# A change to a kernel

A Trainium2 kernel in raw Bass. Each change is traced through the code before it is run; then its result is given, and at the end why.

## The inputs

From the reference program:

~~~python
D_MODEL = 1024
BATCH = 1
SEQ = 256
DEPTH = 2
DEC_BATCH = 8
DEC_SEQ = 4
PAST_LEN = 2048
PAGE_SIZE = 128
N_MIXERS = 2
N_A_LAYERS = (DEPTH + 1) // 2
N_B_LAYERS = DEPTH // 2
D_RNN = D_MODEL
N_RG_BLOCKS = 16
RG_BLOCK = D_RNN // N_RG_BLOCKS
RG_CONV_W = 4
RG_C = 8.0
D_CONV = D_MODEL
CONF_CONV_W = 31
N_KEYS = 128
N_EXPERTS = N_KEYS * N_KEYS
N_RHEADS = 8
D_KEY = 256
D_HALF = D_KEY // 2
TOPK = 16
EXPERT_BLOCK = 128
EPS = 1e-6
kernel_name = 'hawk_conformer_peer_hybrid_step'
~~~

The reference program's inputs, by name, type and shape:

~~~text
x_prompt: float32 [1, 256, 1024]
x_sample: float32 [8, 4, 1024]
state_rglru_h: float32 [1, 8, 1024]
state_rglru_conv: float32 [1, 8, 3, 1024]
state_conformer_conv: float32 [1, 8, 30, 1024]
norm_mix: float32 [2, 1024]
norm_ffn: float32 [2, 1024]
norm_final: float32 [1024]
rg_w_in: float32 [1, 1024, 2048]
rg_conv_w: float32 [1, 4, 1024]
rg_conv_b: float32 [1, 1024]
rg_w_a: float32 [1, 16, 64, 64]
rg_b_a: float32 [1, 1024]
rg_w_i: float32 [1, 16, 64, 64]
rg_b_i: float32 [1, 1024]
rg_lambda: float32 [1, 1024]
rg_w_out: float32 [1, 1024, 1024]
cf_w_pw1: float32 [1, 1024, 2048]
cf_b_pw1: float32 [1, 2048]
cf_dw_w: float32 [1, 31, 1024]
cf_dw_b: float32 [1, 1024]
cf_ln_g: float32 [1, 1024]
cf_ln_b: float32 [1, 1024]
cf_w_pw2: float32 [1, 1024, 1024]
cf_b_pw2: float32 [1, 1024]
peer_w_q: float32 [2, 1024, 2048]
peer_sub_keys: float32 [2, 8, 2, 128, 128]
peer_u: float32 [2, 16384, 1024]
peer_v: float32 [2, 16384, 1024]
~~~

## The kernel

This version passes the check below. Parts that the changes do not touch are left out, as marked.

~~~python
from contextlib import ExitStack
import concourse.bass as bass
from concourse import mybir
ALU = mybir.AluOpType
ACT = mybir.ActivationFunctionType
AX_X = mybir.AxisListType.X
F32 = mybir.dt.float32
F32R = mybir.dt.float32r
BF16 = mybir.dt.bfloat16
U32 = mybir.dt.uint32
P = 128
D = 1024
CH = D // P
TP = 256
NSEQ, SL = 8, 4
TS = NSEQ * SL
T = TP + TS
RG_W, CF_W = 4, 31
SIDE_TAPS = 14
HEADS, KEYS, TOPK = 8, 128, 16
GROUPS = 2 * HEADS
PICKS = HEADS * TOPK
EPS = 1e-6
RG_C = 8.0
LOWEST = -3.0e38
DEPTH = 2
SLOTS = 4
LEAD = 3
HT = 64
HS = 36
BLOCKS = ((0, HS), (HS, HT), (HT, HT + HS), (HT + HS, 2 * HT))
IN0, IN_N = 0, 16
# ... lines 33 to 35 left out
STREAM_V = ((104, 1), (136, 3), (232, 1), (264, 1))
# ... lines 37 to 51 left out
LAYER = layer_slabs()
SLABS = len(LAYER)
TOTAL = DEPTH * SLABS
PASSES = 5
PASS_HALF = (0, 1, 0, 1, 0)
PASS_ENDS = [max(r for r, s in enumerate(LAYER) if s[0] == "V" and s[3] == p) for p in range(PASSES)]
PASS_STARTS = [min(r for r, s in enumerate(LAYER) if s[0] == "V" and s[3] == p) for p in range(PASSES)]
V_AT = [r for r, s in enumerate(LAYER) if s[0] == "V"]
V_INDEX = {r: i for i, r in enumerate(V_AT)}
U_INDEX = {r: i for i, r in enumerate(r for r, s in enumerate(LAYER) if s[0] == "U")}
PAIRS = len(V_INDEX)
RAW = 6
POOL_END = 46
BY_POOL = [n % SLABS < POOL_END and not LEAD <= n % SLABS < Q0 + RAW + LEAD for n in range(TOTAL)]
GTOK = (12, 16, 12, 16)
GCH = [T // t for t in GTOK]
GATE0 = [sum(GCH[:b]) for b in range(4)]
GATES = sum(GCH)
ROUTED = 76
def gate_schedule():
    at = []
    for b in range(4):
        kind = [(s[0], s[2] // HT * 2 + (s[2] % HT >= HS)) if s[0] in "UV" else None for s in LAYER]
        made = max(r for r, k in enumerate(kind) if k == ("U", b))
        first = ROUTED if b == 0 else made + 1
        last = min(r for r, k in enumerate(kind) if k == ("V", b)) - 4
        if b == 1:
            first = min(r for r, k in enumerate(kind) if k == ("V", 0))
        room = [1.5 if LAYER[r][0] == "V" else 2.3 for r in range(first, last + 1)]
        total, done, r = sum(room), 0.0, first - 1
        for c in range(GCH[b]):
            while done <= total * c / GCH[b] and r < last:
                r += 1
                done += room[r - first]
            at.append(r)
    return at
ONEHOTS_AT = gate_schedule()
USE_IN, USE_Q, USE_U, USES = 0, 8, 8 + (Q_N - RAW) // 2, 8 + (Q_N - RAW) // 2 + 64
X_OUT, X_ALL = 8, 8 + 4 * PASSES
SUM_MIX, SUM_FFN, SUM_PIVOT, SUM_MEAN, SUM_VAR, SUM_FINAL = (0, 2), (1, 6), 3, 4, 5, 7
SQ_ACT = {0: 4, 1: 12, 2: 16, 5: 24, 6: 32, 7: 36}
SQ_DVE = {0: 4, 2: 5, 7: 6}
SRC_LRU, SRC_MIX, SRC_FFN, SRC_FINAL = 0, 2 * CH, (CH, 3 * CH), 4 * CH
PIVOT = 4
PUB_MIX, PUB_OUT, PUB_RAW, PUB_FFN = (0, 4), (1, 5), (2, 6), (3, 7)
READS = 2 * (CH - 1)
CF_STORES = 1 + CH
TERMS = 3
SCORED = 9
ADDED = 5
TURN_AT = (72, 74)
EXP_AT = (54, 67, 73)
PICKS_AT = (73, 75)
# ... lines 105 to 111 left out
NCOL = _n
EXT = TP + RG_W - 1 + NSEQ * (SL + RG_W - 1)
EXT_S = TP + RG_W - 1
ZEXT = TP + CF_W - 1 + NSEQ * (SL + CF_W - 1)
ZEXT_S = TP + CF_W - 1
ZROW = SL + CF_W - 1
def build(nc, x0, stream, cols_d, keys_d, blocks_d, cstate_d, y_d, h_d, rgc_d, cfp_d, cfs_d):
    with ExitStack() as ctx:
        def sb(name, shape, dt=F32):
            return ctx.enter_context(nc.sbuf_tensor(name, shape, dt))
        def sem(name):
            return ctx.enter_context(nc.semaphore(name))
        x = sb("x", [P, CH, T])
        act_hi = sb("act_hi", [P, CH, T], F32R)
        act_lo = sb("act_lo", [P, CH, T], F32R)
# ... lines 127 to 138 left out
        rstd = sb("rstd", [P, T])
# ... lines 140 to 145 left out
        flat = hidden[:, :, :].rearrange("p a t -> p (a t)")
        def view(base, lo, *dims):
            n = 1
            for d in dims:
                n *= d
            v = base[:, lo:lo + n]
            names = "abcd"[:len(dims)]
            if len(dims) > 1:
                v = v.rearrange(f"p ({' '.join(names)}) -> p {' '.join(names)}",
                                **dict(zip(names, dims)))
            return v
        CT = CH * T
# ... lines 158 to 164 left out
        z_ext = view(flat, 0, CH, ZEXT)
        wide_w = view(flat, CH * ZEXT, CH, SL, ZROW)
        CV0 = CH * ZEXT + CH * SL * ZROW
        cv = view(flat, CV0, CH, T)
        sq_cf = view(flat, CV0 + CT, CH, T)
        glu_gate = view(flat, CV0 + 2 * CT, 2, T)
        pivot = view(flat, CV0 + 2 * CT + 2 * T, T)
        mean = view(flat, CV0 + 2 * CT + 3 * T, T)
        var = view(flat, CV0 + 2 * CT + 4 * T, T)
        Q_SLOT, TOP_SLOT, SCORE_SLOT = 16, 44, 48
        q_t = view(flat, Q_SLOT * T, GROUPS, T)
        TOPS = (2 * GROUPS + 4) * TOPK
        scores = [view(flat, SCORE_SLOT * T + u * GROUPS * KEYS, (GROUPS, GROUPS, 4)[u], KEYS) for u in range(3)]
        top_v = [view(flat, TOP_SLOT * T + u * GROUPS * TOPK, (GROUPS, GROUPS, 4)[u], TOPK) for u in range(3)]
        top_i = [view(flat, TOP_SLOT * T + TOPS + u * GROUPS * TOPK, (GROUPS, GROUPS, 4)[u], TOPK).bitcast(U32)
                 for u in range(3)]
        A, B, C, E = 0, 2304, 4352, 6400
# ... lines 182 to 201 left out
        def onehot_views(b, buf):
            base, tok, n = 2 * (C, B)[buf], GTOK[b], BLOCKS[b][1] - BLOCKS[b][0]
            j = view(work_b, base, tok // 2, KEYS, 2)
            mask = view(work_b, base + tok * KEYS, tok // 2, n, 2)
            terms = [view(work_b, base + tok * (KEYS + (k + 1) * n), tok // 2, n, 2) for k in range(TERMS)]
            assert tok * (KEYS + (TERMS + 1) * n) <= 4096
            return j, mask, terms
        ps = ctx.enter_context(nc.psum_tensor("ps", [P, 8, 512], F32))
        LIN, NORM, GBANK, ACC = 0, 2, 2, 4
        SMP_BANK = 7
        def score_bank(u):
            return 2 + u % 5
        def out_bank(n):
            return (LIN, LIN + 1, ACC)[n % 3]
        def gate_bank(j):
            return (2, 3, 5, 6, 7)[j % 5]
        landed = [sem(f"landed_{k}") for k in range(SLOTS)]
        w_hi_ready = sem("w_hi_ready")
        lo_by_pool = sem("lo_by_pool")
        lo_by_dve = sem("lo_by_dve")
        slab_used = sem("slab_used")
        evacuated = [sem("evacuated_0"), sem("evacuated_1")]
# ... lines 224 to 228 left out
        x_updated = sem("x_updated")
# ... lines 230 to 235 left out
        src_ready = sem("src_ready")
        silu_ready = sem("silu_ready")
        act_hi_ready = sem("act_hi_ready")
        act_lo_ready = sem("act_lo_ready")
# ... lines 240 to 261 left out
        gated = sem("gated")
        g_hi_ready = sem("g_hi_ready")
        g_lo_ready = sem("g_lo_ready")
        step = sem("step")
        glu_ready = sem("glu_ready")
        wide_ready = sem("wide_ready")
        diag_ready = sem("diag_ready")
        tap_added = sem("tap_added")
        taps_read = sem("taps_read")
        side_ready = sem("side_ready")
        cv_ready = sem("cv_ready")
        centred = sem("centred")
        var_ready = sem("var_ready")
# ... lines 275 to 279 left out
        def pairs(v):
            return v.rearrange("p a (n two) -> p a n two", two=2)
        def per_token(v, shape):
            return v.rearrange("p (a two) -> p a two", two=2).unsqueeze(2).to_broadcast(shape)
        def of_token(v, t):
            return v[:, t // 2, :, t % 2]
        def col(name, c, n=1):
            return cols[:, COLS[name] + c:COLS[name] + c + n]
        def lo_ready(n):
            made = BY_POOL[:n + 1].count(BY_POOL[n])
            return (lo_by_pool if BY_POOL[n] else lo_by_dve), made
        def slots_of(r):
            e = LAYER[r][2] % HT
            return slice(e, e + (1 if LAYER[r][0] == "U" else 2))
        def block_of(r):
            e = LAYER[r][2]
            return 2 * (e // HT) + (e % HT >= HS)
# ... lines 297 to 333 left out
            def wide_weights():
                pool.wait_ge(slab_used, max(r for r in V_AT if block_of(r) == 2) + 1)
                pool.wait_ge(loaded, 16)
                nc.gpsimd.memset(wide_w, 0.0).then_inc(wide_ready, 1)
                pool.wait_ge(wide_ready, 1)
                taps = cols[:, COLS["cf_dw_w"]:COLS["cf_dw_w"] + CF_W * CH].rearrange("p (k c) -> p c k", c=CH)
                for t in range(SL):
                    nc.gpsimd.tensor_copy(wide_w[:, :, t, t:t + CF_W], taps).then_inc(wide_ready, 1)
# ... lines 342 to 350 left out
        def _(act):
            def tap_diagonals(c):
                for k in range(SIDE_TAPS):
                    if c:
                        act.wait_ge(tap_added, SIDE_TAPS * (c - 1) + k + 1)
                    nc.scalar.activation(diag[:, k, :], ident[:, :], ACT.Copy,
                                         scale=col("cf_dw_w", k * CH + c)).then_inc(diag_ready, 1)
# ... lines 358 to 370 left out
            def store_state(n):
                if n == 0:
                    act.wait_ge(evacuated[1], USES + USE_Q)
                    act.dma_start(cfp_d, z_ext[:, :, ZEXT_S - (CF_W - 1):ZEXT_S]).then_inc(stored, 16)
                elif n <= CH:
                    c = n - 1
                    act.dma_start(cfs_d[:, c], z_ext[:, c, ZEXT_S:ZEXT].rearrange(
                        "p (s w) -> p s w", s=NSEQ)[:, :, SL:]).then_inc(stored, 16)
            def split(n):
                if n >= TOTAL:
                    return
                m = n % SLOTS
                act.wait_ge(landed[m], 16 * (n // SLOTS) + 16)
                if n >= SLOTS:
                    act.wait_ge(slab_used, n - SLOTS + 1)
                nc.scalar.copy(w_hi[:, m, :], land[:, m, :]).then_inc(w_hi_ready, 1)
            def square(c, x_count):
                act.wait_ge(x_updated, x_count)
                nc.scalar.activation(sq[:, c, :], x[:, c, :], ACT.Square).then_inc(sq_act, 1)
            def root(n):
                act.wait_ge(summed, n + 1)
                nc.scalar.activation(rstd[:, :], ps[:, NORM, 0:T], ACT.Sqrt, bias=EPS,
                                     scale=1.0 / D).then_inc(std_ready, 1)
            def raw_hi(c, name, c0):
                nc.scalar.activation(act_hi[:, c, :], x[:, c, :], ACT.Copy,
                                     scale=col(name, c0 + c)).then_inc(act_hi_ready, 1)
            def publish(ready, base):
                for c in range(CH):
                    act.wait_ge(ready, base + c + 1)
                    nc.scalar.copy(act_hi[:, c, :], sq[:, c, :]).then_inc(act_hi_ready, 1)
            def layer(L):
                base = L * SLABS
                use = L * USES
                def used(r):
                    act.wait_ge(slab_used, base + r + 1)
                if L:
                    for c in range(4):
                        square(c, X_ALL * L - 3 + c)
                    root(SUM_MIX[L])
                    publish(src_ready, SRC_MIX)
                else:
                    act.wait_ge(loaded, 16)
                    for c in range(CH):
                        if c % 4 == 0:
                            act.wait_ge(x_in[c // 4], 16)
                        raw_hi(c, "norm_mix", 0)
# ... lines 417 to 425 left out
                if L == 0:
                    for n in range(IN_N):
# ... lines 428 to 430 left out
                        if n < CH:
                            c = n
                            if n == 0:
                                act.wait_ge(prefix_ready, 1)
                            act.wait_ge(evacuated[n % 2], use + USE_IN + n // 2 + 1)
                            w, b = col("rg_conv_w", c), col("rg_conv_b", c)
                            nc.scalar.activation(xc[:, c, 0:TP], ext[:, c, 0:TP], ACT.Identity, bias=b, scale=w)
# ... lines 438 to 463 left out
                    for k in range(2):
                        act.wait_ge(evacuated[k], use + USE_Q)
                    for half in range(2):
                        part = gate[:, 4 * half:4 * half + 4, :]
                        nc.scalar.activation(part, part, ACT.Gelu_apprx_tanh).then_inc(gelu_ready, 1)
                    publish(src_ready, SRC_LRU)
                else:
                    for n in range(IN_N):
                        split(base + IN0 + n + LEAD)
                        if n % 2:
                            tap_diagonals(n // 2)
                            continue
                        used(IN0 + n)
                        c = n // 2
                        if c >= 2:
                            act.wait_ge(evacuated[1], use + USE_IN + c - 1)
                        nc.scalar.activation(glu_gate[:, c % 2, :], ps[:, LIN, 0:T], ACT.Sigmoid,
                                             bias=col("cf_b_pw1", CH + c)).then_inc(evacuated[0], 1)
                        if c == CH - 1:
                            act.wait_ge(summed, SUM_PIVOT + 1)
                            nc.scalar.activation(pivot, ps[:, ACC, 0:T], ACT.Copy,
                                                 scale=1.0 / (PIVOT * P)).then_inc(std_ready, 1)
                        if c:
# ... lines 487 to 494 left out
                    act.wait_ge(var_ready, 1)
                    nc.scalar.activation(rstd[:, :], var, ACT.Sqrt, bias=EPS).then_inc(std_ready, 1)
                    for c in range(CH):
                        act.wait_ge(scaled, c + 1)
# ... lines 499 to 501 left out
                        act.wait_ge(silu_ready, c + 1)
                        nc.scalar.copy(act_hi[:, c, :], sq[:, c, :]).then_inc(act_hi_ready, 1)
                for n in range(OUT_N):
                    split(base + OUT0 + n + LEAD)
# ... lines 506 to 514 left out
                def scores_out(b):
                    for u in (2 * b, 2 * b + 1):
                        act.wait_ge(scored, SCORED * L + u + 1)
                        nc.scalar.copy(scores[u % 2][:, 4 * b:4 * b + 4, :].rearrange("p g k -> p (g k)"),
                                       ps[:, score_bank(u), :]).then_inc(scores_copied, 1)
                    if b == 3:
                        act.wait_ge(scored, SCORED * (L + 1))
                        nc.scalar.copy(scores[2].rearrange("p g k -> p (g k)"),
                                       ps[:, SMP_BANK, :]).then_inc(scores_copied, 1)
                for n in range(Q_N):
# ... lines 525 to 527 left out
                    if n == RAW - 1:
                        for c in range(CH):
# ... lines 530 to 532 left out
                            else:
                                used(Q0 + RAW - 1)
                            nc.scalar.copy(act_hi[:, c, :], sq[:, c, :]).then_inc(act_hi_ready, 1)
                    if n % 4 == 1 and n > 1:
                        scores_out(n // 4 - 1)
                    if n >= RAW:
                        used(Q0 + n)
                        nc.scalar.copy(q_t[:, n, :], ps[:, LIN + n % 2, 0:T]).then_inc(evacuated[n % 2], 1)
                    if L == 1:
                        store_state(n)
# ... lines 543 to 549 left out
                for r in range(UA0, SLABS):
                    kind = LAYER[r][0]
                    if r + 1 < SLABS and LAYER[r + 1][0] == "V":
                        v, b = V_INDEX[r + 1], block_of(r + 1)
                        ring = 2 * (v % 2)
                        if v >= 2:
                            act.wait_ge(slab_used, base + V_AT[v - 2] + 1)
                        elif L:
                            act.wait_ge(slab_used, base)
                        act.wait_ge(gated, GATES * L + GATE0[b] + GCH[b])
                        nc.scalar.copy(g_hi[:, ring:ring + 2, :],
                                       hidden[:, slots_of(r + 1), :]).then_inc(g_hi_ready, 1)
                    split(base + r + LEAD)
                    if r == PASS_STARTS[3] + 24 and L == 0:
                        act.dma_start(keys, keys_d[1]).then_inc(loaded_l, 16)
                        act.dma_start(cstate, cstate_d).then_inc(loaded_l, 16)
                    if r == UA0 + 1:
                        scores_out(3)
                    for u in range(2):
                        if r == PICKS_AT[u]:
# ... lines 570 to 578 left out
                    if kind == "U":
# ... lines 580 to 588 left out
                        nc.scalar.activation(hidden[:, e % HT, :], ps[:, LIN + U_INDEX[r] % 2, 0:T],
                                             ACT.Gelu_apprx_tanh).then_inc(evacuated[U_INDEX[r] % 2], 1)
            split(0)
            split(1)
# ... lines 593 to 598 left out
        def _(pe):
            def column_sum(src, ready, count, bank, chunks=CH):
                for c in range(chunks):
                    pe.wait_ge(ready, count + c + 1)
                    mm = nc.tensor.matmul(ps[:, bank, 0:T], ones[:, :], src[:, c, :],
                                          start=(c == 0), stop=(c == chunks - 1))
                mm.then_inc(summed, 1)
            def sum_chunk(c, start, stop):
                return nc.tensor.matmul(ps[:, NORM, 0:T], ones[:, :], sq[:, c, :], start=start, stop=stop)
            def late_sum(n, early):
                if early:
                    pe.wait_ge(sq_dve, SQ_DVE[n])
                    for c in range(4, CH):
                        sum_chunk(c, c == 4, False)
                else:
                    for c in range(4):
                        pe.wait_ge(sq_act, SQ_ACT[n] - 3 + c)
                        mm = sum_chunk(c, False, c == 3)
                    mm.then_inc(summed, 1)
            def three_terms(out, wsl, slot, hi, lo, start, stop):
                nc.tensor.matmul(out, w_hi[:, slot, wsl], hi, start=start, stop=False)
                nc.tensor.matmul(out, w_lo[:, slot, wsl], hi, start=False, stop=False)
                return nc.tensor.matmul(out, w_hi[:, slot, wsl], lo, start=False, stop=stop)
            def linear(n, bank, read, count, published=None, reads=False):
                ready, at = lo_ready(n)
                pe.wait_ge(ready, at)
                if count:
                    pe.wait_ge(read, count)
                for c in range(CH):
                    if published is not None:
                        pe.wait_ge(act_lo_ready, published * CH + c + 1)
                    mm = three_terms(ps[:, LIN + bank, 0:T], slice(c * P, c * P + P), n % SLOTS,
                                     act_hi[:, c, :], act_lo[:, c, :], c == 0, c == CH - 1)
                    if reads and c < CH - 1:
                        mm.then_inc(act_read, 1)
                mm.then_inc(slab_used, 1)
            def v_slab(L, r):
                n, p, v = L * SLABS + r, LAYER[r][3], V_INDEX[r]
                first, last = r == PASS_STARTS[p], r == PASS_ENDS[p]
# ... lines 638 to 641 left out
                def term(ii, c):
                    return three_terms(ps[:, ACC + c, 0:T], slice(ii * 512 + c * P, ii * 512 + c * P + P), m,
                                       g_hi[:, ring + ii, :], g_lo[:, ring + ii, :],
                                       first and ii == 0, last and ii == 1)
                if first or last:
                    for c in range(4):
                        if first and p:
                            pe.wait_ge(x_updated, X_ALL * L + X_OUT + 4 * (p - 1) + c + 1)
                        term(0, c)
                        mm = term(1, c)
                        if last and c < 3:
                            mm.then_inc(acc_done, 1)
                    mm.then_inc(slab_used, 1)
                else:
                    for ii in range(2):
# ... lines 657 to 659 left out
            def expand(L, b, c):
                g = GATES * L + GATE0[b] + c
                pe.wait_ge(onehots_ready, g + 1)
                if g >= 2:
                    pe.wait_ge(gated, g - 1)
                j, mask, terms = onehot_views(b, g % 2)
                n = BLOCKS[b][1] - BLOCKS[b][0]
                for t in range(GTOK[b]):
                    for k in range(TERMS):
                        mm = nc.tensor.matmul(ps[:, GBANK + g % 2, t * n:(t + 1) * n], of_token(j, t),
                                              of_token(terms[k], t), start=(k == 0), stop=(k == TERMS - 1))
                mm.then_inc(expanded, 1)
            def conv_taps(c):
                pe.wait_ge(glu_ready, c + 1)
                if c >= 2:
                    pe.wait_ge(taps_read, c - 1)
                for k in range(SIDE_TAPS):
                    pe.wait_ge(diag_ready, SIDE_TAPS * c + k + 1)
                    nc.tensor.matmul(ps[:, NORM + c % 2, 0:TP], diag[:, k, :], z_ext[:, c, k:k + TP],
                                     start=(k == 0), stop=(k == SIDE_TAPS - 1)).then_inc(tap_added, 1)
            def gate_blocks(c):
                if c == 0:
                    pe.wait_ge(loaded_l, 16 * 5)
                pe.wait_ge(conv_done, c + 1)
                for m in range(2):
                    j = 2 * c + m
                    if j >= 5:
                        pe.wait_ge(block_read, j - 4)
                    nc.tensor.matmul(ps[:, gate_bank(j), 0:T], blocks[:, m, c, :], xc[:, c, :],
                                     start=True, stop=True).then_inc(block_done, 1)
# ... lines 690 to 703 left out
            def score(L, b):
# ... lines 705 to 708 left out
                if b:
                    for k in range(2):
                        pe.wait_ge(evacuated[k], L * USES + USE_Q + 2 * b + 2 - RAW // 2)
                for u in (2 * b, 2 * b + 1):
                    if u >= 5:
# ... lines 714 to 724 left out
            def turn_picks(L, u):
                pe.wait_ge(consts_ready, 5)
                pe.wait_ge(picks_ready, 3 * L + u + 1)
                pe.wait_ge(scores_copied, SCORED * (L + 1))
                for kind in range(3):
                    mm = nc.tensor.transpose(ps[:, ACC + u, kind * P:kind * P + P], picks_tok[:, u, kind, :],
                                             ident[:, :])
                mm.then_inc(picks_turned, 1)
            def layer(L):
                base = L * SLABS
                use = L * USES
                if L:
                    late_sum(SUM_MIX[L], False)
                for n in range(IN_N):
                    if L:
                        linear(base + IN0 + n, n % 2, evacuated[n % 2], use + USE_IN + n // 2,
                               PUB_MIX[L] if n == 0 else None)
                    elif n < 3:
                        linear(IN0 + n, out_bank(n), None, 0, PUB_MIX[L] if n == 0 else None)
                    else:
                        linear(IN0 + n, out_bank(n), evacuated[(n - 3) % 2], USE_IN + (n - 3) // 2 + 1)
                    if L == 0 and n == 1:
                        for c in range(CH):
# ... lines 748 to 816 left out
        def _(dve):
            steps = [0]
            V = nc.vector
            def did(ins):
                steps[0] += 1
                ins.then_inc(step, 1)
            def settle():
                dve.wait_ge(step, steps[0])
            def invert(n):
                dve.wait_ge(std_ready, n + 1)
                did(V.reciprocal(rstd[:, :], rstd[:, :]))
                settle()
            def raw_lo(c, name, c0, published):
                dve.wait_ge(act_hi_ready, published * CH + c + 1)
                V.scalar_tensor_tensor(out=act_lo[:, c, :], in0=x[:, c, :], scalar=col(name, c0 + c),
                                       in1=act_hi[:, c, :].bitcast(F32), op0=ALU.mult,
                                       op1=ALU.subtract).then_inc(act_lo_ready, 1)
            def normed(name, c0, chunks=range(CH)):
                for c in chunks:
                    V.scalar_tensor_tensor(out=sq[:, c, :], in0=x[:, c, :], scalar=col(name, c0 + c),
                                           in1=rstd[:, :], op0=ALU.mult,
                                           op1=ALU.mult).then_inc(src_ready, 1)
            def publish(n, chunks=range(CH)):
                for c in chunks:
                    dve.wait_ge(act_hi_ready, n * CH + c + 1)
                    V.tensor_tensor(act_lo[:, c, :], sq[:, c, :], act_hi[:, c, :].bitcast(F32),
                                    ALU.subtract).then_inc(act_lo_ready, 1)
            def decay_columns():
                lam, s, e = col("rg_lambda", 0, CH), decay[:, 0, :], decay[:, 1, :]
# ... lines 846 to 849 left out
                settle()
                V.tensor_scalar(s, t[1], -1.0, None, ALU.mult).then_inc(decay_exp, 1)
                dve.wait_ge(decay_exp, 2)
                did(V.tensor_scalar(t[1], e, 2.0, None, ALU.add))
# ... lines 854 to 875 left out
            def seqs(v):
                return v.rearrange("p (s w) -> p s w", s=NSEQ)
            def rg_mixer():
                def evacuate(n):
                    c, out = n % CH, ps[:, out_bank(n), 0:T]
                    dve.wait_ge(slab_used, IN0 + n + 1)
                    if n < CH:
                        V.tensor_tensor(ext[:, c, RG_W - 1:EXT_S], out[:, 0:TP], rstd[:, 0:TP], ALU.mult)
                        ins = V.tensor_tensor(seqs(ext[:, c, EXT_S:EXT])[:, :, RG_W - 1:], seqs(out[:, TP:T]),
                                              seqs(rstd[:, TP:T]), ALU.mult)
                    else:
                        ins = V.tensor_tensor(gate[:, c, :], out, rstd[:, :], ALU.mult)
                    ins.then_inc(evacuated[n % 2], 1)
# ... lines 889 to 903 left out
                def squares(half):
                    h4 = slice(4 * half, 4 * half + 4)
                    dve.wait_ge(lru_act, CH + 4 * (half + 1))
                    did(V.tensor_tensor(tmp[:, h4, :], a_g[:, h4, :], a_g[:, h4, :], ALU.mult))
                    settle()
                    V.scalar_tensor_tensor(out=u_g[:, h4, :], in0=tmp[:, h4, :], scalar=1.0,
                                           in1=u_g[:, h4, :], op0=ALU.add,
                                           op1=ALU.mult).then_inc(lru_dve, 1)
# ... lines 912 to 934 left out
                for half in range(2):
# ... lines 936 to 952 left out
                    for c in range(4 * half, 4 * half + 4):
                        V.tensor_tensor(sq[:, c, :], r_h[:, c, :], gate[:, c, :],
                                        ALU.mult).then_inc(src_ready, 1)
                    publish(PUB_OUT[0], range(4 * half, 4 * half + 4))
                V.tensor_copy(h_last[:, :, 0:1], r_h[:, :, TP - 1:TP]).then_inc(states_ready, 1)
                V.tensor_copy(h_last[:, :, 1:],
                              r_h[:, :, TP:T].rearrange("p c (s w) -> p c s w", s=NSEQ)[:, :, :, SL - 1]
                              ).then_inc(states_ready, 1)
            def conformer():
                def glu(c):
                    dve.wait_ge(slab_used, SLABS + IN0 + 2 * c + 2)
                    dve.wait_ge(evacuated[0], USES + USE_IN + c + 1)
                    b = col("cf_b_pw1", c)
                    V.scalar_tensor_tensor(out=z_ext[:, c, CF_W - 1:ZEXT_S], in0=ps[:, LIN + 1, 0:TP],
                                           scalar=b, in1=glu_gate[:, c % 2, 0:TP],
                                           op0=ALU.add, op1=ALU.mult).then_inc(glu_ready, 1)
                    V.scalar_tensor_tensor(
                        out=seqs(z_ext[:, c, ZEXT_S:ZEXT])[:, :, CF_W - 1:],
                        in0=seqs(ps[:, LIN + 1, TP:T]), scalar=b, in1=seqs(glu_gate[:, c % 2, TP:T]),
                        op0=ALU.add, op1=ALU.mult).then_inc(evacuated[1], 1)
                def tap(c, k, dst, add):
                    return V.scalar_tensor_tensor(out=dst, in0=z_ext[:, c, k:k + TP],
                                                  scalar=col("cf_dw_w", k * CH + c), in1=add,
                                                  op0=ALU.mult, op1=ALU.add)
                def conv(c):
                    dve.wait_ge(glu_ready, c + 1)
                    dve.wait_ge(evacuated[1], USES + USE_IN + c + 1)
                    shape = [P, NSEQ, SL, ZROW]
                    did(V.tensor_tensor(conv_prod, seqs(z_ext[:, c, ZEXT_S:ZEXT]).unsqueeze(2).to_broadcast(shape),
# ... lines 982 to 997 left out
                    k = side[-1] + 1
                    tap(c, k, cv[:, c, 0:TP], ps[:, NORM + c % 2, 0:TP]).then_inc(taps_read, 1)
                    did(V.tensor_tensor(first, first, second, ALU.add))
                    did(V.tensor_scalar(cv[:, c, TP:T], cv[:, c, TP:T], col("cf_dw_b", c), None, ALU.add))
                    dve.wait_ge(taps_read, c + 1)
                    for k in range(k + 1, CF_W):
                        dst = (first, cv[:, c, 0:TP])[k % 2]
                        dve.wait_ge(step, steps[0] - 1)
                        did(tap(c, k, dst, dst))
                    settle()
                    V.tensor_tensor(cv[:, c, 0:TP], cv[:, c, 0:TP], first, ALU.add).then_inc(cv_ready, 1)
                def centre(c):
                    dve.wait_ge(std_ready, SUM_PIVOT + 1)
                    dve.wait_ge(cv_ready, c + 1)
                    V.tensor_tensor(cv[:, c, :], cv[:, c, :], pivot, ALU.subtract).then_inc(centred, 1)
                split_lo(SLABS + IN0 + LEAD)
                split_lo(SLABS + IN0 + 1 + LEAD)
                dve.wait_ge(wide_ready, 1 + SL)
                glu(0)
                for c in range(CH):
                    if c < CH - 1:
                        split_lo(SLABS + IN0 + 2 * c + 2 + LEAD)
                    if c < CH - 1:
                        glu(c + 1)
                    conv(c)
# ... lines 1023 to 1031 left out
                def level(c):
                    did(V.tensor_tensor(cv[:, c, :], cv[:, c, :], mean, ALU.subtract))
# ... lines 1034 to 1037 left out
                for c in range(CH):
                    V.tensor_tensor(cv[:, c, :], cv[:, c, :], rstd[:, :], ALU.mult).then_inc(scaled, 1)
                    if c + 2 < CH:
                        level(c + 2)
# ... lines 1042 to 1045 left out
            def add_projection(L):
                for n in range(OUT_N):
                    split_lo(L * SLABS + OUT0 + n + LEAD)
                    dve.wait_ge(slab_used, L * SLABS + OUT0 + n + 1)
                    bias = 0.0 if L == 0 else col("cf_b_pw2", n)
                    V.scalar_tensor_tensor(out=x[:, n, :], in0=ps[:, out_bank(n), 0:T], scalar=bias,
                                           in1=x[:, n, :], op0=ALU.add, op1=ALU.add).then_inc(x_updated, 1)
                    if 2 <= n < 2 + ADDED:
                        c = n - 1
                        dve.wait_ge(sq_act, SQ_ACT[SUM_FFN[L]] - CH + c + 1)
                        if ADDED * L + c > 1:
                            dve.wait_ge(sq_added, ADDED * L + c - 1)
                        V.tensor_tensor(sq[:, 0, :], sq[:, 0, :], sq[:, c, :], ALU.add).then_inc(sq_added, 1)
                    for c in (range(0, 5) if n == 6 else range(5, CH) if n == 7 else ()):
                        raw_lo(c, "norm_ffn", L * CH, PUB_RAW[L])
            def split_lo(n):
                if n >= TOTAL or BY_POOL[n]:
                    return
                k = n % SLOTS
                dve.wait_ge(w_hi_ready, n + 1)
                V.tensor_tensor(w_lo[:, k, :], land[:, k, :], w_hi[:, k, :].bitcast(F32),
                                ALU.subtract).then_inc(lo_by_dve, 1)
# ... lines 1068 to 1086 left out
            def second_level(L, u, next_lo):
                H = cand[u].shape[1]
# ... lines 1089 to 1159 left out
            def soften(L, u):
                H = cand[u].shape[1]
                out = picks_tok[:, u, 2, :] if u < 2 else picks_smp[:, 2, :]
                gates, total = out.rearrange("p (h k) -> p h k", h=H), head_sum[:, u * HEADS:u * HEADS + H]
                dve.wait_ge(exp_ready, 3 * L + u + 1)
                did(V.tensor_reduce(total, gates, AX_X, ALU.add))
                settle()
                did(V.reciprocal(total, total))
                settle()
                V.tensor_tensor(gates, gates, total.unsqueeze(2).to_broadcast([P, H, TOPK]),
                                ALU.mult).then_inc(picks_ready, 1)
# ... lines 1171 to 1186 left out
            def apply(L, b, c):
                g = GATES * L + GATE0[b] + c
                lo, hi = BLOCKS[b]
                if c == 0:
                    for k in range(2):
                        dve.wait_ge(evacuated[k], L * USES + USE_U + hi // 2)
                dve.wait_ge(expanded, g + 1)
                tok = hidden[:, lo % HT:lo % HT + hi - lo, c * GTOK[b]:(c + 1) * GTOK[b]]
                V.tensor_tensor(tok, ps[:, GBANK + g % 2, 0:GTOK[b] * (hi - lo)].rearrange(
                    "p (t i) -> p i t", t=GTOK[b]), tok, ALU.mult).then_inc(gated, 1)
            def add_acc(L, p):
                for c in range(4):
                    if c < 3:
                        dve.wait_ge(acc_done, 3 * (PASSES * L + p) + c + 1)
                    else:
                        dve.wait_ge(slab_used, SLABS * L + PASS_ENDS[p] + 1)
                    dst = x[:, 4 * PASS_HALF[p] + c, :]
                    V.tensor_tensor(dst, ps[:, ACC + c, 0:T], dst, ALU.add).then_inc(x_updated, 1)
            def peer(L):
                base = L * SLABS
                def raw_q(n):
                    dve.wait_ge(slab_used, base + Q0 + n + 1)
                    V.tensor_tensor(q_t[:, n, :], ps[:, out_bank(n), 0:T], rstd[:, :],
                                    ALU.mult).then_inc(raw_read, 1)
                for n in range(RAW):
# ... lines 1212 to 1222 left out
                def next_lo():
                    split_lo(lo_next[0])
                    lo_next[0] += 1
                def some_lo():
                    skipped[0] += 1
                    if skipped[0] % 4 == 0:
                        next_lo()
# ... lines 1230 to 1259 left out
                for r in range(first, SLABS):
# ... lines 1261 to 1275 left out
                        made += 1
                    if r in PASS_ENDS:
                        add_acc(L, PASS_ENDS.index(r))
                    if r == SLABS - 6:
                        dve.wait_ge(x_updated, X_ALL * L + X_OUT + 16)
                        V.tensor_tensor(sq[:, 4:8, :], x[:, 4:8, :], x[:, 4:8, :], ALU.mult).then_inc(sq_dve, 1)
                assert made == applied == GATES
            dve.wait_ge(loaded, 16)
            for c in range(CH):
                raw_lo(c, "norm_mix", 0, PUB_MIX[0])
            dve.wait_ge(x_in[1], 16)
            for c in range(4, CH):
                V.tensor_tensor(sq[:, c, :], x[:, c, :], x[:, c, :], ALU.mult).then_inc(sq_dve, 1)
# ... lines 1289 to 1298 left out
            did(V.tensor_copy(iota_a, iota[:, 0:TOPK].unsqueeze(2).to_broadcast([P, TOPK, TOPK])))
            settle()
            rg_mixer()
            add_projection(0)
            peer(0)
            did(V.memset(z_ext[:, :, 0:CF_W - 1], 0.0))
            invert(SUM_MIX[1])
            normed("norm_mix", CH)
            publish(PUB_MIX[1])
            dve.wait_ge(loaded_l, 16 * 7)
            for c in range(CH):
                did(V.tensor_copy(seqs(z_ext[:, c, ZEXT_S:ZEXT])[:, :, 0:CF_W - 1], cstate[:, c, :, :]))
            settle()
            conformer()
            add_projection(1)
# ... lines 1314 to 1316 left out
def _columns(v):
    return v.reshape(-1, CH, P).transpose(2, 0, 1).reshape(P, -1)
def _linear_slabs(w):
    return w.reshape(CH, P, -1, P).transpose(2, 1, 0, 3).reshape(-1, P, D)
def _layer_slabs(np, w_in, order, w_out, w_q, u, v):
    w_in = _linear_slabs(w_in)[order]
    u = u.reshape(P, P, CH, P).transpose(0, 3, 2, 1).reshape(2, HT, P, D)
    v = v.reshape(2, HT // 2, 2, P, 2, 512).transpose(0, 4, 1, 3, 2, 5).reshape(2, 2, HT // 2, P, D)
    mix = np.concatenate([v[0, 1][:, None], u[1].reshape(HT // 2, 2, P, D)], axis=1).reshape(-1, P, D)
    return [w_in, _linear_slabs(w_out), _linear_slabs(w_q), u[0], v[0, 0], mix, v[1, 0], v[1, 1]]
def kernel(**inputs):
# ... lines 1328 to 1359 left out
    args = [nc.dram_tensor(f"{k}_dram", v.shape, f32, kind="ExternalInput").ap() for k, v in arrays.items()]
    outs = {"y_t": (P, CH, T), "h_t": (P, CH, 1 + NSEQ), "rgc_t": (P, CH, 1 + NSEQ, RG_W - 1),
            "cfp_t": (P, CH, CF_W - 1), "cfs_t": (P, CH, NSEQ, CF_W - 1)}
    args += [nc.dram_tensor(f"{k}_dram", v, f32, kind="ExternalOutput").ap() for k, v in outs.items()]
# ... lines 1364 to 1373 left out
~~~

## The check

Each version is built for the chip and then run in the instruction-level simulator with its race detector on. The run must end, and the outputs must be finite and agree with the reference within bounds. A version can fail by a data race, a semaphore race, a deadlock, NaN or inf, wrong values, a read of memory that it has not written, or a refusal by the build. The simulator fills memory that was never written with NaN and refuses most reads of bytes that still belong to an earlier tile.

## Change 1, to the kernel above

~~~diff
--- before.py
+++ after.py
@@ -86,12 +86,13 @@
             at.append(r)
     return at
 ONEHOTS_AT = gate_schedule()
+LATE = (4, 5, 6, 7, 0, 1, 2, 3)
 USE_IN, USE_Q, USE_U, USES = 0, 8, 8 + (Q_N - RAW) // 2, 8 + (Q_N - RAW) // 2 + 64
 X_OUT, X_ALL = 8, 8 + 4 * PASSES
 SUM_MIX, SUM_FFN, SUM_PIVOT, SUM_MEAN, SUM_VAR, SUM_FINAL = (0, 2), (1, 6), 3, 4, 5, 7
 SQ_ACT = {0: 4, 1: 12, 2: 16, 5: 24, 6: 32, 7: 36}
 SQ_DVE = {0: 4, 2: 5, 7: 6}
-SRC_LRU, SRC_MIX, SRC_FFN, SRC_FINAL = 0, 2 * CH, (CH, 3 * CH), 4 * CH
+SRC_LRU, SRC_FFN, SRC_FINAL = 0, (CH, 2 * CH), 3 * CH
 PIVOT = 4
 PUB_MIX, PUB_OUT, PUB_RAW, PUB_FFN = (0, 4), (1, 5), (2, 6), (3, 7)
 READS = 2 * (CH - 1)
@@ -171,6 +172,7 @@
         pivot = view(flat, CV0 + 2 * CT + 2 * T, T)
         mean = view(flat, CV0 + 2 * CT + 3 * T, T)
         var = view(flat, CV0 + 2 * CT + 4 * T, T)
+        half_in = view(flat, CV0 + 2 * CT + 5 * T, T)
         Q_SLOT, TOP_SLOT, SCORE_SLOT = 16, 44, 48
         q_t = view(flat, Q_SLOT * T, GROUPS, T)
         TOPS = (2 * GROUPS + 4) * TOPK
@@ -213,6 +215,8 @@
             return 2 + u % 5
         def out_bank(n):
             return (LIN, LIN + 1, ACC)[n % 3]
+        def pair_bank(n):
+            return (LIN, LIN + 1, 6, 7)[n % 4]
         def gate_bank(j):
             return (2, 3, 5, 6, 7)[j % 5]
         landed = [sem(f"landed_{k}") for k in range(SLOTS)]
@@ -265,6 +269,7 @@
         step = sem("step")
         glu_ready = sem("glu_ready")
         wide_ready = sem("wide_ready")
+        gate_scaled = sem("gate_scaled")
         diag_ready = sem("diag_ready")
         tap_added = sem("tap_added")
         taps_read = sem("taps_read")
@@ -405,9 +410,10 @@
                     act.wait_ge(slab_used, base + r + 1)
                 if L:
                     for c in range(4):
+                        act.wait_ge(x_updated, X_ALL * L - 3 + c)
+                        raw_hi(c, "norm_mix", CH)
+                    for c in range(4):
                         square(c, X_ALL * L - 3 + c)
-                    root(SUM_MIX[L])
-                    publish(src_ready, SRC_MIX)
                 else:
                     act.wait_ge(loaded, 16)
                     for c in range(CH):
@@ -473,11 +479,11 @@
                         if n % 2:
                             tap_diagonals(n // 2)
                             continue
-                        used(IN0 + n)
+                        if n == 0:
+                            root(SUM_MIX[1])
                         c = n // 2
-                        if c >= 2:
-                            act.wait_ge(evacuated[1], use + USE_IN + c - 1)
-                        nc.scalar.activation(glu_gate[:, c % 2, :], ps[:, LIN, 0:T], ACT.Sigmoid,
+                        act.wait_ge(gate_scaled, c + 1)
+                        nc.scalar.activation(glu_gate[:, c % 2, :], glu_gate[:, c % 2, :], ACT.Sigmoid,
                                              bias=col("cf_b_pw1", CH + c)).then_inc(evacuated[0], 1)
                         if c == CH - 1:
                             act.wait_ge(summed, SUM_PIVOT + 1)
@@ -560,6 +566,10 @@
                         nc.scalar.copy(g_hi[:, ring:ring + 2, :],
                                        hidden[:, slots_of(r + 1), :]).then_inc(g_hi_ready, 1)
                     split(base + r + LEAD)
+                    if r == SLABS - 5 and L == 0:
+                        act.wait_ge(x_updated, X_OUT + 16)
+                        for c in range(4, CH):
+                            raw_hi(c, "norm_mix", CH)
                     if r == PASS_STARTS[3] + 24 and L == 0:
                         act.dma_start(keys, keys_d[1]).then_inc(loaded_l, 16)
                         act.dma_start(cstate, cstate_d).then_inc(loaded_l, 16)
@@ -619,16 +629,16 @@
                 nc.tensor.matmul(out, w_hi[:, slot, wsl], hi, start=start, stop=False)
                 nc.tensor.matmul(out, w_lo[:, slot, wsl], hi, start=False, stop=False)
                 return nc.tensor.matmul(out, w_hi[:, slot, wsl], lo, start=False, stop=stop)
-            def linear(n, bank, read, count, published=None, reads=False):
+            def linear(n, bank, read, count, published=None, reads=False, order=range(CH)):
                 ready, at = lo_ready(n)
                 pe.wait_ge(ready, at)
                 if count:
                     pe.wait_ge(read, count)
-                for c in range(CH):
+                for i, c in enumerate(order):
                     if published is not None:
-                        pe.wait_ge(act_lo_ready, published * CH + c + 1)
+                        pe.wait_ge(act_lo_ready, published * CH + i + 1)
                     mm = three_terms(ps[:, LIN + bank, 0:T], slice(c * P, c * P + P), n % SLOTS,
-                                     act_hi[:, c, :], act_lo[:, c, :], c == 0, c == CH - 1)
+                                     act_hi[:, c, :], act_lo[:, c, :], i == 0, i == CH - 1)
                     if reads and c < CH - 1:
                         mm.then_inc(act_read, 1)
                 mm.then_inc(slab_used, 1)
@@ -733,12 +743,18 @@
             def layer(L):
                 base = L * SLABS
                 use = L * USES
-                if L:
-                    late_sum(SUM_MIX[L], False)
                 for n in range(IN_N):
-                    if L:
-                        linear(base + IN0 + n, n % 2, evacuated[n % 2], use + USE_IN + n // 2,
-                               PUB_MIX[L] if n == 0 else None)
+                    if L and n == 0:
+                        linear(base + IN0, pair_bank(0), evacuated[0], use + USE_IN, PUB_MIX[L], order=LATE)
+                        late_sum(SUM_MIX[L], False)
+                    elif L and n == 1:
+                        linear(base + IN0 + n, pair_bank(n), evacuated[1], use + USE_IN)
+                    elif L and n < 4:
+                        linear(base + IN0 + n, pair_bank(n), x_updated, L * X_ALL)
+                    elif L and n % 2:
+                        linear(base + IN0 + n, pair_bank(n), evacuated[1], use + USE_IN + n // 2 - 1)
+                    elif L:
+                        linear(base + IN0 + n, pair_bank(n), gate_scaled, n // 2 - 1)
                     elif n < 3:
                         linear(IN0 + n, out_bank(n), None, 0, PUB_MIX[L] if n == 0 else None)
                     else:
@@ -826,8 +842,8 @@
                 dve.wait_ge(std_ready, n + 1)
                 did(V.reciprocal(rstd[:, :], rstd[:, :]))
                 settle()
-            def raw_lo(c, name, c0, published):
-                dve.wait_ge(act_hi_ready, published * CH + c + 1)
+            def raw_lo(c, name, c0, published, order=range(CH)):
+                dve.wait_ge(act_hi_ready, published * CH + order.index(c) + 1)
                 V.scalar_tensor_tensor(out=act_lo[:, c, :], in0=x[:, c, :], scalar=col(name, c0 + c),
                                        in1=act_hi[:, c, :].bitcast(F32), op0=ALU.mult,
                                        op1=ALU.subtract).then_inc(act_lo_ready, 1)
@@ -959,16 +975,26 @@
                               r_h[:, :, TP:T].rearrange("p c (s w) -> p c s w", s=NSEQ)[:, :, :, SL - 1]
                               ).then_inc(states_ready, 1)
             def conformer():
+                def gate_in(c):
+                    dve.wait_ge(slab_used, SLABS + IN0 + 2 * c + 1)
+                    if c >= 2:
+                        dve.wait_ge(evacuated[1], USES + USE_IN + c - 1)
+                    V.tensor_tensor(glu_gate[:, c % 2, :], ps[:, pair_bank(2 * c), 0:T], rstd[:, :],
+                                    ALU.mult).then_inc(gate_scaled, 1)
                 def glu(c):
                     dve.wait_ge(slab_used, SLABS + IN0 + 2 * c + 2)
+                    if c:
+                        dve.wait_ge(evacuated[1], USES + USE_IN + c)
+                    did(V.tensor_tensor(half_in, ps[:, pair_bank(2 * c + 1), 0:T], rstd[:, :], ALU.mult))
+                    settle()
                     dve.wait_ge(evacuated[0], USES + USE_IN + c + 1)
                     b = col("cf_b_pw1", c)
-                    V.scalar_tensor_tensor(out=z_ext[:, c, CF_W - 1:ZEXT_S], in0=ps[:, LIN + 1, 0:TP],
+                    V.scalar_tensor_tensor(out=z_ext[:, c, CF_W - 1:ZEXT_S], in0=half_in[:, 0:TP],
                                            scalar=b, in1=glu_gate[:, c % 2, 0:TP],
                                            op0=ALU.add, op1=ALU.mult).then_inc(glu_ready, 1)
                     V.scalar_tensor_tensor(
                         out=seqs(z_ext[:, c, ZEXT_S:ZEXT])[:, :, CF_W - 1:],
-                        in0=seqs(ps[:, LIN + 1, TP:T]), scalar=b, in1=seqs(glu_gate[:, c % 2, TP:T]),
+                        in0=seqs(half_in[:, TP:T]), scalar=b, in1=seqs(glu_gate[:, c % 2, TP:T]),
                         op0=ALU.add, op1=ALU.mult).then_inc(evacuated[1], 1)
                 def tap(c, k, dst, add):
                     return V.scalar_tensor_tensor(out=dst, in0=z_ext[:, c, k:k + TP],
@@ -1001,6 +1027,8 @@
                     did(V.tensor_scalar(cv[:, c, TP:T], cv[:, c, TP:T], col("cf_dw_b", c), None, ALU.add))
                     dve.wait_ge(taps_read, c + 1)
                     for k in range(k + 1, CF_W):
+                        if k == CF_W - 2 and c + 2 < CH:
+                            gate_in(c + 2)
                         dst = (first, cv[:, c, 0:TP])[k % 2]
                         dve.wait_ge(step, steps[0] - 1)
                         did(tap(c, k, dst, dst))
@@ -1013,6 +1041,9 @@
                 split_lo(SLABS + IN0 + LEAD)
                 split_lo(SLABS + IN0 + 1 + LEAD)
                 dve.wait_ge(wide_ready, 1 + SL)
+                invert(SUM_MIX[1])
+                gate_in(0)
+                gate_in(1)
                 glu(0)
                 for c in range(CH):
                     if c < CH - 1:
@@ -1202,6 +1233,9 @@
                         dve.wait_ge(slab_used, SLABS * L + PASS_ENDS[p] + 1)
                     dst = x[:, 4 * PASS_HALF[p] + c, :]
                     V.tensor_tensor(dst, ps[:, ACC + c, 0:T], dst, ALU.add).then_inc(x_updated, 1)
+                    if L == 0 and p == PASSES - 1:
+                        for k in (() if c == 0 else (c - 1,) if c < 3 else (2, 3)):
+                            raw_lo(k, "norm_mix", CH, PUB_MIX[1], LATE)
             def peer(L):
                 base = L * SLABS
                 def raw_q(n):
@@ -1279,6 +1313,9 @@
                     if r == SLABS - 6:
                         dve.wait_ge(x_updated, X_ALL * L + X_OUT + 16)
                         V.tensor_tensor(sq[:, 4:8, :], x[:, 4:8, :], x[:, 4:8, :], ALU.mult).then_inc(sq_dve, 1)
+                    if r == SLABS - 4 and L == 0:
+                        for c in range(4, CH):
+                            raw_lo(c, "norm_mix", CH, PUB_MIX[1], LATE)
                 assert made == applied == GATES
             dve.wait_ge(loaded, 16)
             for c in range(CH):
@@ -1302,9 +1339,6 @@
             add_projection(0)
             peer(0)
             did(V.memset(z_ext[:, :, 0:CF_W - 1], 0.0))
-            invert(SUM_MIX[1])
-            normed("norm_mix", CH)
-            publish(PUB_MIX[1])
             dve.wait_ge(loaded_l, 16 * 7)
             for c in range(CH):
                 did(V.tensor_copy(seqs(z_ext[:, c, ZEXT_S:ZEXT])[:, :, 0:CF_W - 1], cstate[:, c, :, :]))
~~~

### Trace

1. Hunks in order.
- Constants: `LATE` is added, `SRC_MIX` is dropped, and `SRC_FFN`/`SRC_FINAL` are renumbered.
- `half_in` is a view of `flat`; `pair_bank` gives banks 0, 1, 6, 7; `gate_scaled` is a new semaphore.
- Act, layer 1 start: four `raw_hi` then four `square`; `root` and `publish` leave.
- Act input loop: `root` moves to n=0, and the sigmoid now waits `gate_scaled` and works in place on `glu_gate`.
- Act, layer 0, r = SLABS-5: `raw_hi` of chunks 4 to 7.
- PE: `linear` gains `order`; layer 1 input slabs get new banks and waits; `late_sum` moves after slab 0.
- DVE: `raw_lo` gains `order`; `gate_in` is new; `glu` goes through `half_in`; `gate_in(c + 2)` sits inside `conv`; `invert`, `gate_in(0)` and `gate_in(1)` open the conformer; `raw_lo` is in `add_acc` and at SLABS-4; `invert`, `normed` and `publish` leave the main line.

2. Source counts. `src_ready` formerly ran LRU 0-8, FFN 8-16, MIX 16-24, FFN 24-32, FINAL from 32. Without the eight increments of `normed("norm_mix", CH)`, the second FFN starts at 16 and FINAL at 24. The new `(CH, 2 * CH)` and `3 * CH` agree.

3. Is `x` final when `raw_hi` of chunks 4-7 reads it? `x_updated >= X_OUT + 16 = 24` covers 8 projection additions and passes 0-3, and pass 3 has half 1. Pass 4 writes only half 0. The act queue has already waited for every U slab before its gelu, so no PE read of `act_hi` is outstanding. The read is ordered.

4. Can that wait block? DVE executes `add_acc(0, 3)` no later than r = SLABS-6, since its own printed wait for 24 is there. Act at r = SLABS-5 has already issued the `g_hi` copy for SLABS-4 and the split of SLABS-2. PE can finish pass 3 without more from act. No cycle appears here.

5. `raw_lo` counts. Layer 0 publishes four times, so `act_hi_ready` stands at 32. For c=4, `LATE.index(4) = 0` and the wait is 33; c=7 waits 36. In the last `add_acc`, c=1 issues `raw_lo(0)` waiting 37, c=2 issues `raw_lo(1)` waiting 38, and c=3 issues 2 and 3 waiting 39 and 40. Act issues chunk c after `x_updated >= 25 + c`, which the DVE addition just ahead supplies. PE waits `act_lo_ready` 33 through 40 in `LATE` order. The order matches both producers.

6. Does DVE's addition to x[0] race with act's `raw_hi(0)`, or with its own later read? The addition increments `x_updated` to 25, act waits on it, and DVE's `raw_lo(0)` waits for act's 37. The chain orders both, including the same-engine read-after-write that the Trainium skill's VectorE page says the drain does not protect.

7. PE banks in layer 1. Slabs 0 and 1 use banks 0 and 1 behind `evacuated >= 77`. Slabs 2 and 3 use banks 6 and 7, formerly accumulators, behind `x_updated >= 28`, after pass 4 is read. Slab 4 returns to bank 0 and waits `gate_scaled >= 1`; slab 5 returns to bank 1 and waits `evacuated[1] >= 78`; slab 6 waits `gate_scaled >= 2`; slab 7 waits 79; slab 14 waits 6 and slab 15 waits 83. Each names the reader of the bank's previous occupant. The bank rotation is sound.

8. `late_sum(2)` ends in bank 2; `conv_taps(0)` overwrites bank 2 only after `glu_ready >= 1`. That glu follows `invert`, which waits for act's `root` read. Ordered.

9. Placement of `half_in`: CH·ZEXT = 8·558 = 4464, plus 8·4·34 = 1088, gives CV0 = 5552. With 2·CT = 4608 and 5T = 1440 the view begins at 11600 and ends at 11888. `conv_prod`, `first` and `second` are defined in lines left out, so their overlap is undecided and no claim rests on it.

10. Does act's new wait on DVE meet a DVE wait on act? In layer 1 act runs, for n=0:
`split(base + IN0 + n + LEAD)`, which is `split(SLABS + 3)`, bringing `w_hi_ready` to SLABS + 4; then `root(2)`; then `act.wait_ge(gate_scaled, c + 1)`, which is 1. Only at n=1 does it issue `split(SLABS + 4)`, bringing `w_hi_ready` to SLABS + 5.

11. DVE enters `conformer()` with `split_lo(SLABS + IN0 + LEAD)`, waiting `w_hi_ready >= SLABS + 4`: met. Next is `split_lo(SLABS + IN0 + 1 + LEAD)`. With n = SLABS + 4 the early return needs `BY_POOL[n]`; n % SLABS = 4 lies in `LEAD <= 4 < Q0 + RAW + LEAD`, so it is False. DVE therefore waits `w_hi_ready >= SLABS + 5`.

12. Who increments `gate_scaled`? Only `gate_in`, whose first call stands after that second `split_lo`, after `wide_ready` and after `invert`. So DVE waits for act's n=1 split; act waits at n=0 for DVE's first `gate_in`. Both queues are in order.

13. Could an extra split have raised the count? The last layer 0 trip, r = SLABS-1, issues `split(SLABS + 2)`, and n=0 issues SLABS + 3, so the printed numbering is contiguous with one increment each. The previous code had act's n=0 sigmoid wait only for PE slab 0 and read bank 0 directly, so act could reach n=1. The replaced `used(IN0 + n)` broke no such ring; the new wait closes one.

14. Do the other engines free it? PE finishes slabs 0, 1 and 2 from Pool-made low parts and slab 3 from the first `split_lo`, then waits at slab 4 for its low part. Nothing outside act increments `w_hi_ready`, and nothing outside DVE increments `gate_scaled`.

15. Remaining places. Scaling before the bias in `gate_in`/`Sigmoid` and in `half_in` keeps the algebra, as rstd is per token. `half_in` is settled before use, and the next write waits `evacuated[1]`. The in-conv `gate_in(c + 2)` is outside the `step` count, so `steps[0] - 1` keeps its meaning. `rstd` is inverted and settled before its readers.

16. Weighing: the ring of steps 10 to 12 is met on every schedule, at the start of layer 1's mixer. The accesses before it are ordered where printed. The undecided `half_in` overlap lies after the stall. The forecast is a deadlock, with act on `gate_scaled >= 1` and DVE on `w_hi_ready >= SLABS + 5`.

Verdict before the run: it deadlocks (chance of passing: 3 in 100).

### Result

The version deadlocked.

~~~text
DeadlockException: Deadlock detected!
simulate(): machine quiescent with 19 timeline(s) still parked — deadlock:
  core 0 I-1316: parked on SemWait { wait: SyncWait { sync_type: semaphore, id: 104, ant_name: Some("w_hi_ready"), wait_mode: sem_ge_imm, wait_value: Some(330), wait_reg: None }, receive_overhead_ns: 35 }
  core 0 I-16844: parked on SemWait { wait: SyncWait { sync_type: semaphore, id: 153, ant_name: Some("glu_ready"), wait_mode: sem_ge_imm, wait_value: Some(1), wait_reg: None }, receive_overhead_ns: 12 }
  core 0 I-30900: parked on SemWait { wait: SyncWait { sync_type: semaphore, id: 104, ant_name: Some("w_hi_ready"), wait_mode: sem_ge_imm, wait_value: Some(301), wait_reg: None }, receive_overhead_ns: 7 }
[cut]
~~~

## Trying a fix

Steps 10 to 12 found it: with SLABS = 296, `w_hi_ready` 301 is DVE's second `split_lo`, awaiting act's n=1 split behind `gate_scaled`. `glu_ready` 1 is `conv_taps(0)`; 330 is likely Pool's wait. The first `gate_in` must precede that `split_lo`.

~~~diff
--- before.py
+++ after.py
@@ -1040,10 +1040,10 @@
                     V.tensor_tensor(cv[:, c, :], cv[:, c, :], pivot, ALU.subtract).then_inc(centred, 1)
                 split_lo(SLABS + IN0 + LEAD)
-                split_lo(SLABS + IN0 + 1 + LEAD)
                 dve.wait_ge(wide_ready, 1 + SL)
                 invert(SUM_MIX[1])
                 gate_in(0)
+                split_lo(SLABS + IN0 + 1 + LEAD)
+                glu(0)
                 gate_in(1)
-                glu(0)
                 for c in range(CH):
                     if c < CH - 1:
~~~

`gate_in(0)` needs only slab 0 and `rstd`, so act reaches its n=1 split. `gate_in(1)` goes behind `glu(0)`, since it needs slab 2, which PE may issue only after `conv_taps(0)`. The order of DVE's splits and all counts stay. The risk is what the stall hid: the overlap of `half_in` with left-out views, or a left-out PE wait ahead of a slab that an in-conv `gate_in` needs. Neither is indicated, so a pass is more likely. Chance of passing: 77 in 100.

The patched version passed the check.

The pass confirms that the patch cures the ring; it was not run on a chip. "must precede that `split_lo`" is too strong: an earlier split on act would also open it. Putting `gate_in(1)` behind `glu(0)` rests on a guess about where `conv_taps(0)` is called; no run tested it alone. The call sites of `conv_taps` stand in left-out lines.

## Why change 1 failed

The rule comes from the code: each queue meets its waits in program order, so two queues stall when each awaited increment stands behind the other's wait. Before the change, `used(IN0 + n)` at n=0 hung on TensorE's slab 0, whose low part Pool makes, so it asked nothing of the second `split_lo`. A chip would hang too, since the Trainium skill's debugging page lists unsatisfiable semaphore waits as a cause of hangs; not run.

The trace in hindsight. The forecast was right. Steps 10 to 12 decided it.

Step 14 is false in "then waits at slab 4 for its low part". Of the three parked waits shown, the one that fits TensorE is the one on `glu_ready`, which of the printed lines stands in `conv_taps` and in VectorE's `conv`, and VectorE is held earlier, at its second `split_lo`. Where `conv_taps` is called is left out, so that step rested on a guess, and whether TensorE finished slabs 2 and 3 before it parked is not shown. The cycle does not depend on it.

Step 9 left the overlap of `half_in` with `conv_prod`, `first` and `second` open. The failing run stalled before it. The patched version keeps the same view and passed, which settles the doubt for the simulator only. Step 3 leans on U-slab waits in left-out lines.

To carry over. When a wait is added or moved to a counter raised by another engine, list all that must happen, directly or through further engines, before the awaited count is reached. Check that none of it is issued later on the waiting engine's own queue.
